# A change to a kernel

A Trainium2 kernel in Tile. Each change is traced through the code before it is run; then its result is given, and at the end why.

## The inputs

From the reference program:

~~~python
D_MODEL = 1024
BATCH = 1
SEQ = 128
DEPTH = 1
DEC_BATCH = 1
DEC_SEQ = 512
PAST_LEN = 256
GRID_W = 64
HEAD_DIM = 64
MIX_A = D_MODEL // 2
MIX_B = D_MODEL // 4
MIX_C = D_MODEL - MIX_A - MIX_B
N_HEADS_A = MIX_A // (2 * HEAD_DIM)
KEY_DIM_B = HEAD_DIM
VAL_DIM_B = HEAD_DIM
N_HEADS_B = MIX_B // VAL_DIM_B
N_HEADS_C = MIX_C // HEAD_DIM
N_KV_C = N_HEADS_C // 2
GQA_GROUP = N_HEADS_C // N_KV_C
D_FF = 4 * D_MODEL
Q_BLOCK = 128
CHUNK = 64
ROPE_THETA = 10000.0
ROPE_AXIS_PAIRS = HEAD_DIM // 4
ALPHA = (2 * DEPTH) ** 0.25
BETA = (8 * DEPTH) ** -0.25
LN_EPS = 1e-6
RMS_EPS = 1e-6
F_MIN = 1e-6
PROJ_SIZES = (MIX_A, MIX_A, MIX_A,
              N_HEADS_B * KEY_DIM_B, N_HEADS_B * KEY_DIM_B,
              N_HEADS_B * KEY_DIM_B,
              N_HEADS_B * VAL_DIM_B, N_HEADS_B * VAL_DIM_B,
              MIX_C, N_KV_C * HEAD_DIM, N_KV_C * HEAD_DIM)
N_IN = sum(PROJ_SIZES)
kernel_name = 'hybrid_diffusion_diffattn_hgrn2_gqa_step'
~~~

The reference program's inputs, by name, type and shape:

~~~text
x_prompt: float32 [1, 128, 1024]
x_sample: float32 [1, 512, 1024]
cache_a_k: float32 [1, 1, 256, 4, 2, 64]
cache_a_v: float32 [1, 1, 256, 4, 128]
cache_c_k: float32 [1, 1, 256, 2, 64]
cache_c_v: float32 [1, 1, 256, 2, 64]
state_b_fwd: float32 [1, 1, 4, 64, 64]
state_b_bwd: float32 [1, 1, 4, 64, 64]
c: float32 [1, 1024]
c_ctx: float32 [1024]
w_ada: float32 [1, 1024, 6144]
b_ada: float32 [1, 6144]
w_in: float32 [1, 1024, 3328]
w_out: float32 [1, 1024, 1024]
lam_q1: float32 [1, 64]
lam_k1: float32 [1, 64]
lam_q2: float32 [1, 64]
lam_k2: float32 [1, 64]
subln_g: float32 [1, 128]
lb_logits_fwd: float32 [1, 256]
lb_logits_bwd: float32 [1, 256]
gnorm_g: float32 [1, 64]
qnorm_g: float32 [1, 64]
knorm_g: float32 [1, 64]
ln1_g: float32 [1, 1024]
ln1_b: float32 [1, 1024]
ln2_g: float32 [1, 1024]
ln2_b: float32 [1, 1024]
w_ff1: float32 [1, 1024, 4096]
w_ff2: float32 [1, 4096, 1024]
~~~

## The kernel

This version passes the check below. Parts that the changes do not touch are left out, as marked.

~~~python
import itertools
import math
from contextlib import ExitStack
import numpy as np
import concourse.bass as bass
import concourse.tile as tile
from concourse import mybir
from concourse._compat import with_exitstack
F32 = mybir.dt.float32
F32R = mybir.dt.float32r
U8 = mybir.dt.uint8
AF = mybir.ActivationFunctionType
ALU = mybir.AluOpType
AX = mybir.AxisListType
PSUM = bass.MemoryType.PSUM
P = 128
# ... lines 17 to 28 left out
NF = DFF // P
HALF = NTOK // 2
# ... lines 31 to 53 left out
def hybrid_layer_kernel(ctx: ExitStack, tc: tile.TileContext, T):
    nc = tc.nc
    V, A, G, PE = nc.vector, nc.scalar, nc.gpsimd, nc.tensor
# ... lines 57 to 72 left out
    def split(hi, lo, src):
        A.copy(hi, src)
        V.tensor_tensor(lo, src, f32(hi), op=ALU.subtract)
    def wslots(name, src, cols, kper, row0=0, nslot=None, swap=False, pool=wp):
# ... lines 77 to 79 left out
        for s in range(nslot):
            raw = pool.tile([P, kper * n], F32, tag="wr", name=f"{name}_r{s}", bufs=NWR)
# ... lines 82 to 139 left out
    with ExitStack() as sctx:
# ... lines 141 to 191 left out
        def first_gemm(j, cols):
            for i in cols:
                h, l = (w[:, i * P : (i + 1) * P] for w in w01[j])
                for st, mv, first, last in ((h, xh, True, False), (h, xl, False, False), (l, xh, False, True)):
                    PE.matmul(acc[i][:, 0:384], st, mv[:, j, 0:384], start=first and j == 0, stop=last and j == NK - 1)
                    PE.matmul(acc[3 + i // 2][:, i % 2 * 256 : i % 2 * 256 + 256], st, mv[:, j, 384:NTOK],
                              start=first and j == 0 and i != 1, stop=last and j == NK - 1 and i > 0,
# ... lines 199 to 289 left out
    def lam_():
# ... lines 291 to 297 left out
        V.tensor_tensor(lam[:, 2:3], lam[:, 0:1], lam[:, 1:2], op=ALU.subtract)
# ... lines 299 to 311 left out
    V.tensor_tensor(lbt[:, 0, :], colc[:, 17:21], colc[:, 17:21], op=ALU.subtract)
# ... lines 313 to 315 left out
    V.tensor_tensor(lbt[:, 3, :], lbt[:, 2, :], lbt[:, 2, :], op=ALU.subtract)
# ... lines 317 to 354 left out
        V.tensor_tensor(q, q, t, op=ALU.mult)
# ... lines 356 to 378 left out
    def b_scores(h):
# ... lines 380 to 399 left out
        V.tensor_tensor(qhat, qhat, q, op=ALU.mult)
        khts = []
        for p0, npair in GROUPS:
# ... lines 403 to 431 left out
            for L in LEVELS:
# ... lines 433 to 435 left out
                V.tensor_tensor(d3, b3, b3[:, :, L : L + 1].to_broadcast([P, n // (2 * L), 2 * L]), op=ALU.subtract)
# ... lines 437 to 447 left out
            V.tensor_tensor(d3, b3, b3[:, :, 4:5].to_broadcast([P, n // 8, 8]), op=ALU.subtract)
# ... lines 449 to 518 left out
        V.tensor_tensor(sq, sq, g1, op=ALU.mult)
        V.tensor_tensor(o1, o1, sq, op=ALU.mult)
# ... lines 521 to 534 left out
        V.tensor_tensor(dst, dst, tmp, op=ALU.add)
# ... lines 536 to 561 left out
    def keys(g):
        tags = (("a_kd0", "a_kd1"), ("a_vh", "a_vl"))[g.par]
        g.k = [p1t(tags[m], [P, NKEY], F32R, name=f"k{m}{g.name}") for m in range(2)]
        for lo, n, srcs in ((0, NLAT, [z[:, g.kcol : g.kcol + P] for z in g.z[1:]]),
# ... lines 566 to 569 left out
            for m in range(2):
                r, o = slice(m * HD, (m + 1) * HD), slice((1 - m) * HD, (2 - m) * HD)
                A.copy(g.k[m][r, lo : lo + n], pk[r, 0:n])
                V.tensor_tensor(g.k[m][o, lo : lo + n], pk[r, 0:n], f32(g.k[m][r, lo : lo + n]), op=ALU.subtract)
    def queries(g, pairs):
        if not hasattr(g, "q"):
            g.q = {}
        for j, (col, ms) in enumerate(pairs):
# ... lines 578 to 580 left out
            for hf, (tag, m) in enumerate(ms):
# ... lines 582 to 588 left out
                V.scalar_tensor_tensor(ql[r], src, QSCALE, f32(qd[r]), op0=ALU.mult, op1=ALU.subtract)
# ... lines 590 to 599 left out
    def softmax_map(g, tag, t, sm, col, name):
        qd, ql, m = g.q[tag]
        ps = ps_s(f"pss{name}")
        qs = slice((t - 1) * P, t * P)
        for lo, n in ((0, 512), (512, 256)):
            PE.matmul(ps[:, lo : lo + n], qd[:, qs], g.k[m][:, lo : lo + n], start=True, stop=False)
            PE.matmul(ps[:, lo : lo + n], ql[:, qs], g.k[m][:, lo : lo + n], start=False, stop=True)
# ... lines 607 to 675 left out
        V.tensor_tensor(sm, sm, cvec, op=ALU.mult)
# ... lines 677 to 853 left out
        V.scalar_tensor_tensor(g, f32(g), lows, r, op0=ALU.mult, op1=ALU.add)
# ... lines 855 to 1002 left out
    V.tensor_tensor(b2, b2, sh2, op=ALU.add)
    right.close()
    out = ExitStack()
    wop = out.enter_context(tc.tile_pool(name="wop", bufs=1, side="right", reuse_waits="tile"))
    wo_raw = wop.tile([P, 2, 1024], F32, tag="wr", name="wo_raw")
    for i in (3, 0, 1, 2, 4):
        wop.tile([P, 2, 1024], F32R, tag=f"w{i}", name=f"wo_{i}")
    mparts, mpool = {}, {}
    for i, (lo, n) in enumerate(((384, 256), (0, 384))):
        mp = out.enter_context(tc.tile_pool(name=f"mxp{i}", bufs=1, side="right", reuse_waits="tile"))
        mpool[lo] = mp
        mparts[lo] = [mp.tile([P, NK, n], F32R, tag=f"mx{p}", name=f"mx{p}{lo}") for p in "hl"]
    for lo, n in ((0, 384), (384, 256)):
        for k in range(NK):
            split(mparts[lo][0][:, k], mparts[lo][1][:, k], mixed[:, blk[k], lo : lo + n])
    def mcols(k, t):
        h, l = mparts[0 if t < 3 else 384]
        c = t % 3 * P
        return (h[:, k, c : c + P], l[:, k, c : c + P])
    big.close()
    xnp = ctx.enter_context(tc.tile_pool(name="xnp", bufs=1, reuse_waits="tile"))
    xn = xnp.tile([P, NT, D], F32, tag="xn", name="xn")
    for t in range(NT):
        nc.gpsimd.dma_start(xn[:, t, :], T["x_prompt"] if t == 0 else T["x_sample"][(t - 1) * P : t * P, :])
    rowp = ctx.enter_context(tc.tile_pool(name="rowp", bufs=1, reuse_waits="tile"))
    stp = ctx.enter_context(tc.tile_pool(name="stp", bufs=1, reuse_waits="tile"))
    dram = ctx.enter_context(tc.tile_pool(name="hdram", bufs=1, space=bass.MemoryType.DRAM))
    stens = ctx.enter_context(ExitStack())
    sps = stens.enter_context(tc.tile_pool(name="stens", bufs=1, reuse_waits="tile"))
    psums = ctx.enter_context(ExitStack())
    fps = [psums.enter_context(tc.tile_pool(name="outps", bufs=8, space=PSUM, reuse_waits="tile"))]
    def ps_f(name):
        return fps[0].tile([P, 512], F32, tag="f", name=name)
    sums = {}
    def parts(*names):
        for n in names:
            t = sps.tile([P, 2, 4, HALF], F32R, tag=n, name=n)
            sums[n] = [t[:, 0], t[:, 1]]
    rawp = stens.enter_context(tc.tile_pool(name="quads", bufs=1, reuse_waits="tile"))
    raws = {(i, j): rawp.tile([P, 4, HALF], F32, tag=f"q{i}{j}", name=f"q{i}{j}") for j in range(2) for i in range(2)}
    def gate_rows(name, n, pss=None):
        out = []
        for v in range(2):
            row = rowp.tile([P, 512], F32, tag=f"row{v}", name=f"{name}{n}{v}")
            pm = pss[v] if pss else ps_f(f"psab{name}{n}{v}")
            PE.matmul(pm, sel[:, v * P : (v + 1) * P], grows[:, n * 512 : (n + 1) * 512], start=True, stop=True)
            A.copy(row, pm)
            out.append(row)
        return out
    def small(tag, shape, name, bufs=2):
        return rowp.tile(shape, F32, tag=tag, name=name, bufs=bufs)
    def residual(t, n, ps, grow, alpha):
        sl = slice(n * 512, (n + 1) * 512)
        g = grow[1 if t == 0 else 0]
        tmp = small("t2k", [P, 512], f"rt{alpha}{t}{n}", 3)
        V.tensor_tensor(tmp, ps, g, op=ALU.mult)
        if alpha is None:
            V.tensor_tensor(xn[:, t, sl], xn[:, t, sl], tmp, op=ALU.add)
        else:
            V.scalar_tensor_tensor(xn[:, t, sl], xn[:, t, sl], alpha, tmp, op0=ALU.mult, op1=ALU.add)
    stats = {}
    def half_stats(t, n, tagn):
        if n == 0:
            stats[t] = rowp.tile([P, 2, 6], F32, tag=f"bs{t}", name=f"bs{tagn}{t}")
        V.bn_stats(stats[t][:, n, :], xn[:, t, n * 512 : (n + 1) * 512])
    def mean_rstd(t, tagn):
        mv = small("mv", [P, 3], f"mv{tagn}{t}")
        V.bn_aggr(mv[:, 0:2], stats[t])
        A.activation(mv[:, 1:2], mv[:, 1:2], AF.Ln, bias=eps)
        A.activation(mv[:, 1:2], mv[:, 1:2], AF.Exp, scale=-0.5)
        V.tensor_scalar(mv[:, 2:3], mv[:, 0:1], -1.0, None, op0=ALU.mult)
        return mv[:, 2:3], mv[:, 1:2]
    def norm_stats(t):
        mv = small("mv", [P, 3], f"mva{t}")
        V.bn_aggr(mv[:, 0:2], stats[t])
        V.tensor_scalar(mv[:, 2:3], mv[:, 0:1], -1.0, None, op0=ALU.mult)
        return mv
    def normalize(t, mv):
        A.activation(mv[:, 1:2], mv[:, 1:2], AF.Ln, bias=eps)
        A.activation(mv[:, 1:2], mv[:, 1:2], AF.Exp, scale=-0.5)
# ... lines 1083 to 1090 stand in the diff
                PE.transpose(pst[t, q][:, k * P : (k + 1) * P], xn[:, t, kk * P : (kk + 1) * P], ident)
    def h2(t, q, *which):
        v = 1 if t == 0 else 0
        spans = ((0, 64, 0, 256), (64, 64, 1, 0)) if t == 2 else ((0, P, t // 3, t * P - t // 3 * HALF),)
        for o, n, th, c0 in (spans[i] for i in which or range(len(spans))):
# ... lines 1096 to 1102 stand in the diff
    def sum_hi(n, src, lo=0, hi=HALF):
        A.copy(sums[n][0][:, :, lo:hi], src[:, :, lo:hi])
    def sum_lo(n, src, lo=0, hi=HALF):
        V.tensor_tensor(sums[n][1][:, :, lo:hi], src[:, :, lo:hi], f32(sums[n][0][:, :, lo:hi]), op=ALU.subtract)
    NU = NF // 2
    U = {}
    class Unit:
        pass
    def load(u, pool, tag):
        g = U[u] = Unit()
        g.w = {}
        g.r = pool.tile([P, 2, 4, 2, P], F32, tag=tag, name=f"wf_r{u}")
        for i in range(2):
            nc.sync.dma_start(
                g.r[:, i].rearrange("p k c n -> p k (c n)"),
# ... lines 1118 to 1129 stand in the diff
        names, off = {1: (("b11",), 0), 2: (("b21", "b22"), 2), 3: (("t1", "t3", "t2", "t4"), 0)}[what]
        src = g.t if what == 3 else g.r[:, 0:1, :, 0, :] if what == 1 else g.r[:, 1].rearrange("p k c n -> p c k n")
        lo, hi = lo or 0, hi or len(names)
        if what == 3:
            h, l = f3[o][0][:, lo:hi], f3[o][1][:, lo:hi]
        elif what == 1 and u == 0:
            h, l = first_b11[:, 0:1], first_b11[:, 1:2]
        else:
            n = len(names)
            h, l = f12[o][:, off + lo : off + hi], f12[o][:, off + n + lo : off + n + hi]
        for i in range(lo, hi):
            g.w[names[i]] = (h[:, i - lo], l[:, i - lo])
        return h, l, src[:, lo:hi]
    def hi_(*a):
        h, l, src = part(*a)
        A.copy(h, src)
    def lo_(*a):
        h, l, src = part(*a)
        V.tensor_tensor(l, src, f32(h), op=ALU.subtract)
    def wo_weights(n):
        out = []
        for s in range(4):
            i = n * 4 + s
            w = wop.tile([P, 2, 1024], F32R, tag=f"w{i % NWS}", name=f"wo{n}_{s}")
            raw = wo_raw[:, i % 2]
            nc.sync.dma_start(raw.rearrange("p (k n) -> p k n", n=512),
                              T["w_out"][s * 256 : (s + 1) * 256, n * 512 : (n + 1) * 512].rearrange("(k p) n -> p k n", p=P))
            split(w[:, 0], w[:, 1], raw)
            out += [(w[:, 0, k * 512 : (k + 1) * 512], w[:, 1, k * 512 : (k + 1) * 512]) for k in range(2)]
        return out
    def wo_gemm(t, n, wk, bank="f"):
        ps = fps[0].tile([P, 512], F32, tag=bank, name=f"pswo{n}{t}")
        for k in range(NK):
            mm3(ps, mcols(k, t), wk[k], k == 0, k == NK - 1)
        return ps
    first_b11 = rawp.tile([P, 2, 4, P], F32R, tag="q10", name="b11_0")
    g1r = gate_rows("g1", 0)
    wk = wo_weights(0)
    for t in range(NT):
        ps = wo_gemm(t, 0, wk)
        residual(t, 0, ps, g1r, ALPHA)
        half_stats(t, 0, "a")
        if t == 0:
            load(0, sps, "s1")
            load(1, sps, "a22")
        if t == 2:
            b_sums(0, sps, "s2")
        if t == 3:
            b_sums(1, stp, "st")
            hi_(0, 1)
            lo_(0, 1)
    raws[1, 0] = rawp.tile([P, 4, HALF], F32, tag="q10", name="q10")
    region = ctx.enter_context(ExitStack())
    region.enter_context(tc.manual_schedule(engines={mybir.EngineType.PE, mybir.EngineType.Activation, mybir.EngineType.DVE, mybir.EngineType.SP}))
    wk = wo_weights(1)
    parts("a11", "a12")
    mvs = {}
    for t in range(NT):
        ps = wo_gemm(t, 1, wk, "y" if t == 4 else "f")
# ... lines 1189 to 1195 stand in the diff
        if 0 < t < 4:
            turn(t - 1)
# ... lines 1198 to 1215 stand in the diff
            sum_hi("a11", raws[0, 0], 0, 256)
            lo_(0, 2)
            normalize(2, mvs[2])
            sum_lo("a11", raws[0, 0], 0, 256)
            sum_hi("a12", raws[0, 1], 0, 256)
            sum_lo("a12", raws[0, 1], 0, 256)
        elif t == 3:
            h2(2, 0, 0)
            h2(2, 1, 0)
            sum_hi("a11", raws[0, 0], 256)
            normalize(3, mvs[3])
            sum_lo("a11", raws[0, 0], 256)
            sum_hi("a12", raws[0, 1], 256)
# ... lines 1229 to 1234 stand in the diff
        out = []
        for q in range(2):
            r = get(f"{nm}{q}")
            nc.gpsimd.dma_start(r, T[nm][:, q * 512 : (q + 1) * 512].to_broadcast([P, 512]))
            out.append(r)
        return out
    hid = {}
    def banks(u):
        U[u].ps = {b: fps[0].tile([P, 512], F32, tag=b, name=f"ps{b}{u}") for b in "xy"}
    def prod(u, b, sn, wn, start):
        ps = U[u].ps[b][:, 0:HALF]
        sh, sl = sums[sn]
        wh, wl = U[u].w[wn]
        for k in range(4):
            for i, (a_, b_) in enumerate(((wh, sh), (wh, sl), (wl, sh))):
                PE.matmul(ps, a_[:, k, :], b_[:, k, :], start=start and k == 0 and i == 0, stop=k == 3 and i == 2,
                          skip_group_check=True)
    def keep(u, i):
        t = kept[:, (3 * u + i - 1) % 6, :]
        A.copy(t, U[u].ps["x"][:, 0:HALF])
        setattr(U[u], f"s{i}", t)
    def relu2(v, src, on_act):
        if on_act:
            A.activation(v, src, AF.Relu)
            A.activation(v, v, AF.Square)
        else:
            V.scalar_tensor_tensor(v, src, 0.0, src, op0=ALU.max, op1=ALU.mult)
    def out_sum(u, b, s, j, th, on_act):
        g = U[u]
        v = st[:, u % 2, j, th * HALF : (th + 1) * HALF]
        V.tensor_tensor(v, g.ps[b][:, 0:HALF], s, op=ALU.add)
        relu2(v, v, on_act)
    def m1(u):
        prod(u, "x", "a11", "b11", True)
    def m2(u):
        prod(u, "y", "a12", "b21", True)
    def m6(u):
        prod(u, "x", "s2", "t2", False)
    def m5(u):
        U[u].ps["z"] = fps[0].tile([P, 512], F32, tag="z", name=f"psz{u}")
        prod(u, "z", "s1", "t1", True)
    def m7(u):
        prod(u, "x", "s3", "t3", False)
    def m4(u):
        prod(u, "x", "a22", "t4", False)
    def m3(u):
        prod(u, "z", "s4", "b22", False)
    def c11(u):
        out_sum(u, "y", U[u].s1, 0, 0, False)
    def c22(u):
        out_sum(u, "z", U[u].s3, 1, 1, False)
    def c21(u):
        relu2(st[:, u % 2, 0, HALF:NTOK], U[u].ps["x"][:, 0:HALF], True)
        store(u, 0)
    def c12(u):
        out_sum(u, "z", U[u].s2, 1, 0, True)
        store(u, 1)
    parked = {}
    def store(u, j):
        i = 2 * u + j
        t = st[:, u % 2, j, :]
        if i < NF - 4:
            parked[i] = dram.tile([P, NTOK], F32, tag=f"hd{i}", name=f"hd{i}")
            nc.gpsimd.dma_start(parked[i], t)
        else:
            hid[i] = t
    def gate2(i, tag):
        r = wop.tile([P, 2, 4, 256], F32, tag=tag, name=f"wad2{i}")
        c0 = 5 * D + i * 256
        for h in range(2):
            nc.sync.dma_start(r[:, h], T["w_ada"][h * 512 : (h + 1) * 512, c0 : c0 + 256].rearrange("(k p) n -> p k n", p=P))
        return lambda: gate_part(c0, None, small("t2k", [P, 512], f"adar2{i}", 3)[:, 0:256], i,
                                 [r[:, h, k] for h in range(2) for k in range(4)],
                                 fps[0].tile([P, 512], F32, tag="f", name=f"psadag2{i}"))
    s1r, s2r, s3r = (wop.tile([P, 4, HALF], F32, tag=f"w{i}", name=f"s{i + 1}r") for i in range(3))
    def sums12(lo, hi):
        c = slice(lo, hi)
        V.tensor_tensor(s1r[:, :, c], raws[1, 0][:, :, c], raws[1, 1][:, :, c], op=ALU.add)
        V.tensor_tensor(s2r[:, :, c], s1r[:, :, c], raws[0, 0][:, :, c], op=ALU.subtract)
# ... lines 1314 to 1340 stand in the diff
    sum_lo("s2", s2r, 192)
    parts("s1")
    sum_hi("s1", s1r)
# ... lines 1344 to 1349 stand in the diff
    keep(0, 2)
    m5(0)
    V.tensor_tensor(s3r, raws[0, 0], raws[1, 0], op=ALU.subtract)
    sums["s3"] = [rawp.tile([P, 4, HALF], F32R, tag=f"q{i}0", name=f"s3{i}") for i in range(2)]
    sum_hi("s3", s3r)
    lo_(1, 3, 0, 2)
    lo_(1, 2, 1, 2)
    m6(1)
    keep(1, 2)
    m5(1)
    sum_lo("s3", s3r)
    lo_(1, 3, 3, 4)
    m7(0)
    parts("a22")
    sum_hi("a22", raws[1, 1])
    sum_lo("a22", raws[1, 1])
    hi_(2, 1)
    hi_(2, 2, 0, 1)
    keep(0, 3)
    m7(1)
# ... lines 1370 to 1377 stand in the diff
    m4(0)
    m4(1)
# ... lines 1380 to 1401 stand in the diff
        split(gh, gl, rows_)
        wall.extend([p[:, i] for p in w] for i in range(2))
        hall.extend((gh[:, i], gl[:, i]) for i in range(2))
    def ff2_raw(dst, i, n):
        nc.sync.dma_start(dst, T["w_ff2"][i * P : (i + 2) * P, n * 512 : (n + 1) * 512].rearrange("(k p) n -> p k n", p=P))
    def rows2(ap):
        return ap[:, 0 : 2 * NTOK].rearrange("p (i n) -> p i n", n=NTOK)
    wall, hall = [], []
    for u in range(2, NU):
        more = u + 1 < NU
        gate = None
        banks(u)
        if u + 2 < NU:
            load(u + 2, wop, f"w{u % 2}")
        elif more:
            raw0 = wop.tile([P, 2, 512], F32, tag="w0", name="wg0_r")
            ff2_raw(raw0, NF - 4, 0)
        m1(u)
        keep(u, 1)
        if u > 2:
            c22(u - 1)
        if more:
            b_sums(u + 1, wop, "w2")
            hi_(u + 1, 1)
        else:
            early = sps.tile([P, 1024 + 2 * NTOK], F32, tag="a11", name="early")
            raw1 = early[:, 0:1024].rearrange("p (k n) -> p k n", n=512)
            ff2_raw(raw1, 0, 0)
            for i in range(2):
                nc.sync.dma_start(early[:, 1024 + i * NTOK : 1024 + (i + 1) * NTOK], parked[i])
        if u > 2:
            m4(u - 1)
            c21(u - 1)
            m3(u - 1)
        if more:
            lo_(u + 1, 1)
            hi_(u + 1, 2)
            if u > 2:
                c12(u - 1)
            lo_(u + 1, 2)
            hi_(u + 1, 3)
        else:
            c12(u - 1)
            f = f12[0].rearrange("p a k n -> p a (k n)")
            pair((f[:, 0:2], f[:, 2:4]), *(rows2(f3[0][i].rearrange("p a k n -> p (a k n)")) for i in range(2)), raw0, st[:, 0])
        m2(u)
        c11(u)
        m6(u)
        keep(u, 2)
        if more:
            lo_(u + 1, 3)
            if 8 <= u < 12:
                gate = gate2(u - 8, f"w{(u + 1) % 2}")
        else:
            w1 = wop.tile([P, 4, 512], F32R, tag="w1", name="wg0_p")
            gs = [wop.tile([P, 2, NTOK], F32R, tag=f"w{i}", name=f"g0_{i}") for i in (2, 0)]
            pair((w1[:, 0:2], w1[:, 2:4]), *gs, raw1, rows2(early[:, 1024:]))
        m5(u)
        m7(u)
        keep(u, 3)
        if gate:
            gate()
    acc = [fps[0].tile([P, 512], F32, tag=b, name=f"psy0{t}") for t, b in enumerate("ffxyz")]
    def pair_gemm(t, m):
        for i in (m, m + 1):
            mm3(acc[t], [p[:, t * P : (t + 1) * P] for p in hall[i]], wall[i], i == 0, False)
    c22(NU - 1)
    pair_gemm(0, 0)
    m4(NU - 1)
    c21(NU - 1)
    pair_gemm(1, 0)
    m3(NU - 1)
    c12(NU - 1)
    for t in range(2, NT):
        pair_gemm(t, 0)
    for t in range(NT):
        pair_gemm(t, 2)
    out.close()
    stens.close()
    hp = ctx.enter_context(tc.tile_pool(name="hidp", bufs=1, reuse_waits="tile"))
    ep = ctx.enter_context(tc.tile_pool(name="ep", bufs=1, side="right", reuse_waits="tile"))
    for tag in ("wh1", "wl1", "wr1", "wr0", "wh0", "wl0", "gh0", "gl0", "gh1", "gl1", "gh2", "gl2", "gh3", "gl3",
                "wh2", "wl2", "gh4", "gl4", "gh5", "gl5", "wh3", "wl3", "gh6", "gl6", "gh7", "gl7", "wh4", "wl4"):
        ep.tile([P, NTOK] if tag[0] == "g" else [P, 2, 512], F32 if tag[1] == "r" else F32R, tag=tag, name=f"{tag}_")
    order = [NF - 4, NF - 3] + list(range(NF - 4)) + [NF - 2, NF - 1]
    for i in range(NF - 8):
        hid[i] = hp.tile([P, NTOK], F32, tag=f"hid{i}", name=f"hidb{i}")
    l1 = [[hp.tile([P, NTOK], F32, tag=f"hid{NF - 8 + 2 * i + q}", name=f"{nm}{q}")[:, 0:512] for q in range(2)]
          for i, nm in enumerate(("ln1_g", "ln1_b"))]
    def alpha_rows(s):
        if s == 0:
            for i, nm in enumerate(("ln1_g", "ln1_b")):
                for q in range(2):
                    nc.gpsimd.dma_start(l1[i][q], T[nm][:, q * 512 : (q + 1) * 512].to_broadcast([P, 512]))
        elif s == 4:
            for i in range(2):
                for q in range(2):
                    A.mul(l1[i][q], l1[i][q], ALPHA)
        elif 4 < s < 5 + 2 * NT:
            t, q = divmod(s - 5, 2)
            sl = slice(q * 512, (q + 1) * 512)
            V.tensor_tensor(xn[:, t, sl], xn[:, t, sl], l1[0][q], op=ALU.mult)
            V.tensor_tensor(xn[:, t, sl], xn[:, t, sl], l1[1][q], op=ALU.add)
        elif s == 5 + 2 * NT:
            for i in range(NF - 8, NF - 4):
                hid[i] = hp.tile([P, NTOK], F32, tag=f"hid{i}", name=f"hidb{i}")
    ws, gs = itertools.count(), itertools.count()
    for n in range(2):
        last = NF - 8
        if n:
            psums.close()
            fps[0] = ctx.enter_context(tc.tile_pool(name="endps", bufs=8, space=PSUM, reuse_waits="tile"))
            acc = [ps_f(f"psy{n}{t}") for t in range(NT)]
            wall, hall = [], []
        for m, i in enumerate(order):
            if n == 0 and m < 4:
                continue
            if i % 2 == 0:
                w = next(ws)
                raw = ep.tile([P, 2, 512], F32, tag=f"wr{w % NWR}", name=f"wg{n}_{i}r")
                nc.sync.dma_start(raw, T["w_ff2"][i * P : (i + 2) * P, n * 512 : (n + 1) * 512].rearrange("(k p) n -> p k n", p=P))
                wk = [ep.tile([P, 2, 512], F32R, tag=f"w{p}{w % NWS}", name=f"wg{n}_{i}{p}") for p in "hl"]
                split(*wk, raw)
            if n == 0 and i in parked:
                nc.sync.dma_start(hid[i], parked[i])
# ... lines 1527 to 1532 stand in the diff
            hall.append((hh, hl))
            if m < last:
                for t in range(NT):
                    ts_ = slice(t * P, (t + 1) * P)
                    mm3(acc[t], (hh[:, ts_], hl[:, ts_]), wall[m], m == 0, False)
        if n == 0:
# ... lines 1539 to 1545 stand in the diff
        for t in range(NT):
            ts_ = slice(t * P, (t + 1) * P)
            for m in range(last, NF):
                mm3(acc[t], (hall[m][0][:, ts_], hall[m][1][:, ts_]), wall[m], False, m == NF - 1)
            residual(t, n, acc[t], g2r, None)
            half_stats(t, n, "b")
            if n == 1:
                nmu, rstd = mean_rstd(t, "b")
                for q in range(2):
                    sl = slice(q * 512, (q + 1) * 512)
                    V.scalar_tensor_tensor(xn[:, t, sl], xn[:, t, sl], nmu, l2[0][q], op0=ALU.add, op1=ALU.mult)
                for q in range(2):
                    sl = slice(q * 512, (q + 1) * 512)
                    V.scalar_tensor_tensor(xn[:, t, sl], xn[:, t, sl], rstd, l2[1][q], op0=ALU.mult, op1=ALU.add)
                    dst = T["y_prompt"] if t == 0 else T["y_sample"][(t - 1) * P : t * P, :]
                    nc.sync.dma_start(dst[:, sl], xn[:, t, sl])
_SHAPES = {
    "x_prompt": (128, 1024), "x_sample": (512, 1024),
    "cache_a_k": (256, 512), "cache_a_v": (256, 512), "cache_c_k": (256, 128), "cache_c_v": (256, 128),
    "state_b_fwd": (4, 64, 64), "state_b_bwd": (4, 64, 64), "c": (8, 128), "c_ctx": (8, 128),
    "w_ada": (1024, 6144), "b_ada": (1, 6144), "w_in": (1024, 3328), "w_out": (1024, 1024),
    "lam_q1": (1, 64), "lam_k1": (1, 64), "lam_q2": (1, 64), "lam_k2": (1, 64), "subln_g": (1, 128),
    "lb_logits_fwd": (4, 64), "lb_logits_bwd": (4, 64), "gnorm_g": (1, 64), "qnorm_g": (1, 64),
    "knorm_g": (1, 64), "ln1_g": (1, 1024), "ln1_b": (1, 1024), "ln2_g": (1, 1024), "ln2_b": (1, 1024),
    "w_ff1": (1024, 4096), "w_ff2": (4096, 1024),
}
_OUTS = [
    ("y_prompt", (128, 1024), (1, 128, 1024)), ("y_sample", (512, 1024), (1, 512, 1024)),
    ("new_a_k", (128, 512), (1, 1, 128, 4, 2, 64)), ("new_a_v", (128, 512), (1, 1, 128, 4, 128)),
    ("new_c_k", (128, 128), (1, 1, 128, 2, 64)), ("new_c_v", (128, 128), (1, 1, 128, 2, 64)),
    ("new_state_fwd", (4, 64, 64), (1, 1, 4, 64, 64)), ("new_state_bwd", (4, 64, 64), (1, 1, 4, 64, 64)),
]
def _constants():
    f = np.float32
    grid = 64
    row = np.repeat(np.arange(NLAT // grid, dtype=f), grid)
    col = (np.arange(NLAT) % grid).astype(f)
    inv = (f(10000.0) ** (-np.arange(16, dtype=f) / f(16))).astype(f)
    ang = np.concatenate([row[:, None] * inv, col[:, None] * inv], axis=-1).astype(f)
    c, s = np.cos(ang).astype(f), np.sin(ang).astype(f)
    cd = np.repeat(c, 2, axis=1)
    sd = np.stack([-s, s], axis=-1).reshape(NLAT, HD)
    def lay(a):
        return np.ascontiguousarray(a.reshape(4, P, HD).transpose(1, 0, 2).reshape(P, 4 * HD))
    i = np.arange(CH)
    si, ti = i[:, None], i[None, :]
    m = [si // 16 == ti // 16, (si // 8 == ti // 8) & (si < ti), (si // 8 == ti // 8) & (si > ti), si == ti]
    masks = np.tile(np.stack(m, axis=1).astype(f).reshape(CH, 4 * CH), (2, 1))
    scanm = np.ones((P, NTOK), f)
    scanm[:, ::CH] = 0.0
    return {"k_ident": np.eye(P, dtype=f), "k_rope_c": lay(cd), "k_rope_s": lay(sd), "k_masks": masks,
            "k_scanm": scanm}
def kernel(**inputs):
    import concourse.bacc as _bacc
    from concourse.bass_utils import run_bass_kernel_spmd as _run
    nc = _bacc.Bacc("TRN2", target_bir_lowering=False, num_devices=1)
    arrays, aps = {}, {}
    def add(name, a):
        a = np.ascontiguousarray(a)
        arrays[f"in_{name}"] = a
        aps[name] = nc.dram_tensor(f"in_{name}", a.shape, mybir.dt.from_np(a.dtype), kind="ExternalInput").ap()
    for name, shape in _SHAPES.items():
        add(name, np.asarray(inputs[name]).reshape(shape))
    add("b_ada8", np.asarray(inputs["b_ada"]).reshape(48, 128))
    add("ln1_g8", np.asarray(inputs["ln1_g"]).reshape(8, 128))
    add("ln1_b8", np.asarray(inputs["ln1_b"]).reshape(8, 128))
    for name, a in _constants().items():
        add(name, a)
    for name, shape, _ in _OUTS:
        aps[name] = nc.dram_tensor(f"out_{name}", shape, F32, kind="ExternalOutput").ap()
    with tile.TileContext(nc) as tc:
        hybrid_layer_kernel(tc, aps)
    r = _run(nc, [arrays], core_ids=[0])
    return tuple(r.results[0][f"out_{name}"].reshape(full) for name, _, full in _OUTS)
~~~

## The check

Each version is built for the chip and then run in the instruction-level simulator with its race detector on. The run must end, and the outputs must be finite and agree with the reference within bounds. A version can fail by a data race, a semaphore race, a deadlock, NaN or inf, wrong values, a read of memory that it has not written, or a refusal by the build. The simulator fills memory that was never written with NaN and refuses most reads of bytes that still belong to an earlier tile. Tile gives a tile its slot at its first write; tiles of one tag take their slots in the order in which the code first writes them, while other ready work may be reordered; a deadlock over slots is found when the kernel is built. The race detector takes semaphore waits and drains, with what follows from them, as order. Queue order serves between TensorE's matmuls and transposes, except in the row-tile case below; on another engine it does not order a compute instruction's write after an earlier compute instruction's read, whatever the distance. It also counts as data races, when nothing orders them, two engines on one PSUM bank and 32-partition quadrant, reads included; two matmuls from different row tiles of one tiling mode into one bank and quadrant; and two Pool instructions in which different Q7 cores both read or both write the same 16 partitions, the cores being counted from each operand's start partition. A wait on an engine's compute instruction covers its earlier compute instructions. Most reads of SBUF or PSUM bytes last written under another tensor's name are refused, padding included.

## Change 1, to the kernel above

~~~diff
--- before.py
+++ after.py
@@ -1083,8 +1083,8 @@
         A.mul(mv[:, 2:3], mv[:, 2:3], mv[:, 1:2])
         A.activation(xn[:, t, :], xn[:, t, :], AF.Identity, scale=mv[:, 1:2], bias=mv[:, 2:3])
     pst = {}
-    def turn(t, bank="f"):
-        for q in range(2):
+    def turn(t, bank="f", qs=(0, 1)):
+        for q in qs:
             pst[t, q] = fps[0].tile([P, 512], F32, tag=bank, name=f"psh{t}{q}")
             for k in range(4):
                 kk = q * 4 + k
@@ -1096,7 +1096,7 @@
             for k in range(4):
                 kk = q * 4 + k
                 dst, src = raws[th, q][:, k, c0 : c0 + n], pst[t, q][:, k * P + o : k * P + o + n]
-                if q:
+                if q and t:
                     V.tensor_scalar(dst, src, a2[:, kk, v : v + 1], b2[:, kk, v : v + 1], op0=ALU.mult, op1=ALU.add)
                 else:
                     A.activation(dst, src, AF.Identity, scale=a2[:, kk, v : v + 1], bias=b2[:, kk, v : v + 1])
@@ -1118,12 +1118,17 @@
                 T["w_ff1"][i * 512 : (i + 1) * 512, u * 256 : (u + 1) * 256].rearrange("(k p) n -> p k n", p=P),
             )
     def b_sums(u, pool, tag):
+        b_sums3(u, pool, tag)
+        b_sum4(u)
+    def b_sums3(u, pool, tag):
         g = U[u]
         r = g.r
         g.t = t = pool.tile([P, 4, 4, P], F32, tag=tag, name=f"wf_t{u}")
         V.tensor_tensor(t[:, 0:2], r[:, :, :, 1, :], r[:, 0].rearrange("p k c n -> p c k n"), op=ALU.subtract)
         V.tensor_tensor(t[:, 2], r[:, 1, :, 1, :], t[:, 0], op=ALU.subtract)
-        V.tensor_tensor(t[:, 3], r[:, 1, :, 0, :], t[:, 2], op=ALU.subtract)
+    def b_sum4(u):
+        g = U[u]
+        V.tensor_tensor(g.t[:, 3], g.r[:, 1, :, 0, :], g.t[:, 2], op=ALU.subtract)
     f12, f3 = [None] * 2, [None] * 2
     def part(u, what, lo=None, hi=None):
         g, o = U[u], u % 2
@@ -1189,7 +1194,7 @@
         if t == 3:
             psums.close()
             fps[0] = psums.enter_context(tc.tile_pool(name="ffps", bufs=2, space=PSUM, reuse_waits="tile"))
-            for b in "xzyf":
+            for b in "xzfy":
                 fps[0].tile([P, 512], F32, tag=b, name=f"ps_{b}")
         if t == 0:
             g1r = gate_rows("g1", 1)
@@ -1198,18 +1203,18 @@
         if t == 2:
             f12 = [mpool[0].tile([P, 6, 4, P], F32R, tag=f"mx{p}", name=f"wf12{p}") for p in "hl"]
             hi_(0, 2)
-            lo_(0, 3)
         residual(t, 1, ps, g1r, ALPHA)
         half_stats(t, 1, "a")
         mvs[t] = norm_stats(t)
         if t == 0:
             normalize(0, mvs[0])
+            f3[0] = [wop.tile([P, 4, 4, P], F32R, tag=tag, name=f"wf3{p}0") for p, tag in (("h", "wr"), ("l", "w3"))]
+            hi_(0, 3)
         elif t == 1:
             h2(0, 0)
             h2(0, 1)
             normalize(1, mvs[1])
-            f3[0] = [wop.tile([P, 4, 4, P], F32R, tag=tag, name=f"wf3{p}0") for p, tag in (("h", "wr"), ("l", "w3"))]
-            hi_(0, 3)
+            lo_(0, 3)
         elif t == 2:
             h2(1, 0)
             h2(1, 1)
@@ -1229,6 +1234,7 @@
             sum_lo("a12", raws[0, 1], 256)
             hi_(1, 1)
             hi_(1, 2, 0, 1)
+            h2(2, 1, 1)
     f3[1] = [mpool[384].tile([P, 4, 4, P], F32R, tag=f"mx{p}", name=f"wf3{p}1") for p in "hl"]
     kept = wop.tile([P, 6, HALF], F32, tag="w4", name="kept")
     def l_rows(nm, get):
@@ -1314,27 +1320,26 @@
     banks(0)
     banks(1)
     m1(0)
-    keep(0, 1)
+    turn(3, qs=(1,))
+    m2(0)
     h2(2, 0, 1)
+    turn(3, qs=(0,))
     lo_(1, 1)
-    h2(2, 1, 1)
-    m2(0)
-    turn(3)
-    normalize(4, mvs[4])
-    m1(1)
-    turn(4, "z")
     h2(3, 1)
     lo_(1, 2, 0, 1)
+    normalize(4, mvs[4])
+    turn(4, "z")
+    h2(3, 0)
+    h2(4, 0)
+    h2(4, 1)
+    m1(1)
     m2(1)
-    h2(3, 0)
+    keep(0, 1)
     keep(1, 1)
     sums12(0, 192)
-    h2(4, 0)
-    h2(4, 1)
-    hi_(1, 3, 2, 3)
     parts("s2")
     sum_hi("s2", s2r, 0, 192)
-    hi_(1, 3, 0, 2)
+    hi_(1, 3, 2, 3)
     sums12(192, HALF)
     sum_lo("s2", s2r, 0, 192)
     sum_hi("s2", s2r, 192)
@@ -1344,6 +1349,7 @@
     sum_lo("s1", s1r)
     load(2, wop, "w0")
     lo_(1, 3, 2, 3)
+    hi_(1, 3, 0, 2)
     hi_(1, 3, 3, 4)
     hi_(1, 2, 1, 2)
     m6(0)
@@ -1370,8 +1376,8 @@
     V.tensor_tensor(s2r, raws[0, 1], s2r, op=ALU.subtract)
     sums["s4"] = [rawp.tile([P, 4, HALF], F32R, tag=f"q{i}1", name=f"s4{i}") for i in range(2)]
     st = stp.tile([P, 2, 2, NTOK], F32, tag="st", name="st")
+    sum_hi("s4", s2r)
     c11(0)
-    sum_hi("s4", s2r)
     sum_lo("s4", s2r)
     load(3, wop, "w1")
     keep(1, 3)
@@ -1380,22 +1386,23 @@
     c21(0)
     c22(0)
     m3(0)
-    c11(1)
+    c21(1)
     c22(1)
-    c21(1)
     lo_(2, 1)
     m3(1)
+    b_sums3(2, wop, "w2")
+    hi_(2, 3, 2, 3)
+    lo_(2, 3, 2, 3)
     lo_(2, 2, 0, 1)
     c12(0)
-    b_sums(2, wop, "w2")
-    hi_(2, 3, 2, 3)
-    lo_(2, 3, 2, 3)
     hi_(2, 3, 0, 2)
+    c11(1)
     lo_(2, 3, 0, 2)
+    b_sum4(2)
     hi_(2, 3, 3, 4)
+    c12(1)
     lo_(2, 3, 3, 4)
     hi_(2, 2, 1, 2)
-    c12(1)
     lo_(2, 2, 1, 2)
     def pair(w, gh, gl, raw, rows_):
         split(w[0], w[1], raw)
@@ -1527,6 +1534,8 @@
             g = next(gs)
             hh, hl = (ep.tile([P, NTOK], F32R, tag=f"g{p}{g % 8}", name=f"g{p}{n}{i}") for p in "hl")
             split(hh, hl, hid[i])
+            if n == 0 and m == 20:
+                g2r = gate_rows("g2", 0, [fps[0].tile([P, 512], F32, tag=b, name=f"psabg2{b}") for b in "xy"])
             if n == 0 and m >= 8:
                 alpha_rows(m - 8)
             wall.append([p[:, i % 2] for p in wk])
@@ -1539,7 +1548,8 @@
             for i in range(2):
                 nc.sync.dma_start(hid[i], parked[i])
             region.close()
-        g2r = gate_rows("g2", n, [fps[0].tile([P, 512], F32, tag=b, name=f"psabg2{b}") for b in "xy"] if n == 0 else None)
+        else:
+            g2r = gate_rows("g2", n)
         if n == 1:
             l2 = [l_rows(nm, lambda name, i=i: hp.tile([P, NTOK], F32, tag=f"hid{2 * i + int(name[-1])}", name=name)[:, 0:512])
                   for i, nm in enumerate(("ln2_g", "ln2_b"))]
~~~

### Trace

1. Hunks in order.
 - `turn` gains `qs`; it touches the PSUM tag f/z tiles `psh{t}{q}`.
 - `h2` sends t=0, q=1 to `A.activation` instead of `V.tensor_scalar`; it touches `raws[0,1]` columns 0:128.
 - `b_sums` splits into `b_sums3` (t[0:3]) and `b_sum4` (t[3]).
 - The `ffps` tag order becomes x, z, f, y: two banks each, eight in all.
 - `f3[0]` (wop tags wr, w3) and `hi_(0, 3)` move to t=0, and `lo_(0, 3)` to t=1.
 - `h2(2, 1, 1)` moves into the t=3 branch; it touches `raws[1,1]` columns 0:64.
 - After `m1(0)`, the turns, h2 calls, m1/m2, keeps and `hi_(1, 3, ...)` are reordered; tags f, z, x, y, w4.
 - `hi_(1, 3, 0, 2)` moves after `lo_(1, 3, 2, 3)`.
 - `c11(0)` and `sum_hi("s4", s2r)` swap.
 - `c11(1)`, `c21(1)`, `b_sums3(2)`, `b_sum4(2)` and `c12(1)` are reordered; they touch `st` and tag w2.
 - The n=0 `g2r` moves inside the loop at m=20, tags x and y; n=1 takes `gate_rows("g2", n)`.

2. `h2` on ScalarE: the Trainium skill's PSUM page lets ScalarE read PSUM, and the destination is an fp32 SBUF tile. Scale and bias are `[P, 1]` slices, as for q=0. `turn(0)` precedes `h2(0, 1)` at t=1. Legal.

3. Are the slots for `f3[0]` free at t=0? Tag wr holds `wo_raw`, last read by `split` in `wo_weights(1)`, before the loop. Tag w3 is first written by `lo_(0, 3)` at t=1. The priming tags w0 to w4 indicate NWS=5, so `wo_weights(1)` has i=4..7 and takes w4, w0, w1, w2. Tag w3 therefore still holds `wo0_3`, whose last readers are the n=0 gemms, already earlier on PE. The source `g.t` was filled by `b_sums(0, sps, "s2")` in the n=0 loop. The suspicion closes.

4. Tag f: `turn(2)` at t=3 takes both slots (`psh20`, `psh21`). Does `turn(3, qs=(1,))` wait for ever? `psh21` has its last reader, `h2(2, 1, 1)`, in the t=3 branch, so one slot frees. Even if the third tile had to wait for `psh20`, its reader `h2(2, 0, 1)` is an ACT instruction that needs only `m1(0)` (the last reader of `first_b11` in q10), and `m1(0)` stands before the turn on PE. `turn(3, qs=(0,))` comes after both releases. Tag z is empty before `turn(4, "z")`, and `h2(4, 0)` and `h2(4, 1)` drain it before `m5(0)`. Tag y holds `pswo14`, read by `residual(4)`, then `psy0` and `psy1`. No cycle.

5. Coverage of th=1: t=2 writes columns 0:64, t=3 writes 64:192 (384-320=64), t=4 writes 192:320. `sums12(0, 192)` needs h2(2,·,1) and h2(3,·), and all of them precede it. `normalize(4, mvs[4])` precedes `turn(4, "z")`. `keep(0, 1)` now follows `m2(1)`, but still precedes `m6(0)`, which is the next accumulation onto `psx0`. It also precedes `c11(0)`, which reads `s1`. Sound.

6. `hi_(1, 3, 2, 3)` precedes `lo_(1, 3, 2, 3)`; `hi_(1, 3, 0, 2)` precedes `lo_(1, 3, 0, 2)`, which precedes `m5(1)`. Every reader of `g.t` of unit 1 (tag st) comes before `c11(0)`, the first write of `st`. `c11(0)` on DVE and `sum_hi("s4", s2r)` on ACT share no operand. The swap is harmless.

7. Tail for unit 0: `c11(0)` writes `st[:, 0, 0, 0:320]`; `c21(0)` writes `st[:, 0, 0, 320:640]`, then `store(0, 0)` sends the whole row. Both halves are written before the send.

8. Tail for unit 1 in the new order: `c21(0)`, `c22(0)`, `m3(0)`, `c21(1)`, `c22(1)`, `lo_(2, 1)`, `m3(1)`, `b_sums3(2)`, and so on, with `c11(1)` only after `hi_(2, 3, 0, 2)`. Does anything in `c21(1)` need `c11(1)`? Its body is `relu2(st[:, u % 2, 0, HALF:NTOK], ...)`, then `store(u, 0)`. In `store(1, 0)`, i = 2*1+0 = 2 and `t = st[:, 1, 0, :]`, all 640 columns. With NF = DFF // P = 32, i < 28, so `nc.gpsimd.dma_start(parked[i], t)` is issued.
 Who has written `st[:, 1, 0, 0:320]` by then? `out_sum(u, "y", U[u].s1, 0, 0, False)` from `c11(1)` is its only writer, and that now comes later in the code. `c11(0)`, `c21(0)` and `c22(0)` write only `st[:, 0, ...]`; `c21(1)` writes only columns 320:640. The diff removes the earlier `c11(1)` and adds exactly one, and the loop from u=2 never issues it for unit 1.

9. Could dependency tracking place `c11(1)` before the DMA? Dependencies follow code order, so the DMA read comes first and `c11(1)` becomes a write after a read that waits for the DMA. The late write cannot supply the data on any schedule.
 What is in those bytes? `st` is [P, 2, 2, 640], so row (1, 0) starts at float 1280 and the missing part is floats 1280:1600. The earlier tile of tag st, `wf_t1`, is [P, 4, 4, 128] = 2048 floats and covers this range. The bytes were last written under `wf_t1`, by `b_sums(1, stp, "st")`. The DMA reads bytes of an earlier tile, which the simulator refuses.

10. Remaining places. `c22(1)` still precedes `m3(1)`, so psz1 is read before it changes. `b_sum4(2)` follows `b_sums3(2)` and precedes `hi_(2, 3, 3, 4)`; `hi_(2, 3, 2, 3)` and `hi_(2, 3, 0, 2)` read only t[0:3]. Tag w2 held `s3r`, whose readers `sum_hi("s3", s3r)` and `sum_lo("s3", s3r)` are earlier. `c12(1)` follows `m3(1)`, and `store(1, 1)` has both halves, from `c22(1)` and `c12(1)`.

11. `g2r` at m=20 uses tags x and y with two slots each. `acc` holds f, f, x, y, z, one x and one y, leaving one of each. The `row0`/`row1` tiles are read by `residual` later, and the n=1 `gate_rows` comes after those reads. No fault here.

12. The one certain fault is step 8: `store(1, 0)` inside `c21(1)` sends a row whose first half `c11(1)` has not written, and the bytes still hold `wf_t1`. It is met on every schedule. The slot changes show no cycle that would stop the build first. The forecast is a refused read of another tile's data.

Verdict before the run: it reads memory that it has not written, or goes out of bounds (chance of passing: 2 in 100).

### Result

The version read memory that it had not written, or went out of bounds.

~~~text
RuntimeError: Attempt to read data for sbuf tensor st_5822 (id: 684) accessed memory that's potentially conflicting with
  - wf_t1_5278 (line 1126, id: 644)
~~~

## Trying a fix

Step 8 found it: `st_5822` (id 684) is the tile that `store(1, 0)` sends before `c11(1)`, and `wf_t1_5278` (id 644), allocated at line 1126, left the old bytes. Splitting the store from `c21(1)` keeps the late `c11(1)`; printed `c12` calls and later `c21` calls are complete.

~~~diff
--- before.py
+++ after.py
@@ -1387,5 +1387,5 @@
     c22(0)
     m3(0)
-    c21(1)
+    relu2(st[:, 1, 0, HALF:NTOK], U[1].ps["x"][:, 0:HALF], True)
     c22(1)
     lo_(2, 1)
@@ -1398,4 +1398,5 @@
     hi_(2, 3, 0, 2)
     c11(1)
+    store(1, 0)
     lo_(2, 3, 0, 2)
     b_sum4(2)
~~~

The ScalarE half keeps its early place, and the DMA now follows both writers of the row, so Tile makes it wait for them. No tile or bank is added. `psy1` is still read before the loop, and the next write of that `st` row comes in unit 3. The remaining risk is a later fault, perhaps around `g2r` at m=20, that the refused read hid; its slots and readers trace clean. Chance of passing: 90 in 100.

The patched version passed the check.

The passed check confirms that the row's two halves are written before it is sent, and that no later fault was hidden; the patched version was not run on a chip. The patch cures the fault. The moved `c11(1)` keeps its late place; what is given up is the early place of the row's store in the code, which now stands after `store(0, 1)` too. No hunk was run alone.

## Why change 1 failed

The rule that decides the case is in the code: one store sends a row that two helpers fill, so it must stand after both. Tile derives dependencies in code order, so a write placed later can only wait for the read. Before the change the order `c11(1)`, `c22(1)`, `c21(1)` protected the store.

A chip would be harmed too: by the code, stale weight sums would go to `parked[2]` and be reloaded as `hid[2]` for the second feed-forward product. Not run on a chip.

The trace in hindsight. The forecast was right, by the true cause. Step 8 decided it by opening `store` inside `c21(1)` and asking who writes columns 0:320; step 9 named the tile that the message confirms. Step 3 rested on an inferred NWS of 5, whose definition is left out. That the failing version ran at all settles that no slot deadlock stopped the build. The patched version clears the other moves of steps 2 to 7, 10 and 11 together, in the simulator only, and it brought out no second fault.

To carry over. When a call that ends in a store, or a call that writes part of what it sends, is moved, open the storing call and check that every part of the row it sends has its writer earlier in the code, including halves written by a different helper.
